# A change to a kernel

A Trainium2 kernel in raw Bass. Each change is traced through the code before it is run; then its result is given, and at the end why.

## The inputs

From the reference program:

~~~python
D_MODEL = 1024
BATCH = 1
SEQ = 256
DEPTH = 2
A_HEADS = 8
A_HEAD_DIM = 64
A_WIDTH = A_HEADS * A_HEAD_DIM
MOBA_BLOCK = 256
MOBA_TOPK = 3
MOBA_Q_CHUNK = 64
REL_BUCKETS = 32
REL_MAX_DIST = 128
S5_WIDTH = D_MODEL - A_WIDTH
S5_GROUP = 16
S5_GROUPS = S5_WIDTH // S5_GROUP
S5_STATE = 64
C_HEADS = 8
C_HEAD_DIM = D_MODEL // C_HEADS
C_WIDTH = C_HEADS * C_HEAD_DIM
C_CONV = 4
C_CHUNK = 64
D_FF = 4 * D_MODEL
N_EVEN = (DEPTH + 1) // 2
N_ODD = DEPTH // 2
DN_ALPHA = (2 * DEPTH) ** 0.25
DN_BETA = (8 * DEPTH) ** -0.25
LN_EPS = 1e-5
RMS_EPS = 1e-6
L2_EPS = 1e-6
NEG_INF = -1e30
kernel_name = 'moba_s5_gated_deltanet_deepnorm_hybrid'
~~~

The reference program's inputs, by name, type and shape:

~~~text
x: float32 [1, 256, 1024]
rel_table: float32 [32, 8]
ev_w_in: float32 [1, 1024, 2048]
ev_w_out: float32 [1, 1024, 1024]
s5_lambda_re: float32 [1, 32, 64]
s5_lambda_im: float32 [1, 32, 64]
s5_b_re: float32 [1, 32, 64, 16]
s5_b_im: float32 [1, 32, 64, 16]
s5_c_re: float32 [1, 32, 16, 64]
s5_c_im: float32 [1, 32, 16, 64]
s5_d: float32 [1, 512]
s5_log_dt: float32 [1, 32]
s5_w_glu: float32 [1, 512, 512]
s5_b_glu: float32 [1, 512]
od_w_in: float32 [1, 1024, 4112]
od_conv_w: float32 [1, 4, 3072]
od_a_log: float32 [1, 8]
od_dt_bias: float32 [1, 8]
od_norm_w: float32 [1, 128]
od_w_out: float32 [1, 1024, 1024]
ln_mix_g: float32 [2, 1024]
ln_mix_b: float32 [2, 1024]
mlp_w1: float32 [2, 1024, 4096]
mlp_w2: float32 [2, 4096, 1024]
ln_ffn_g: float32 [2, 1024]
ln_ffn_b: float32 [2, 1024]
~~~

## The kernel

This version passes the check below. Parts that the changes do not touch are left out, as marked.

~~~python
import math
from contextlib import ExitStack
import concourse.bass as bass
from concourse import mybir
P = 128
SEQ = 256
DM = 1024
TM = SEQ // P
KC = DM // P
NW = 512
AH, AD = 8, 64
AW = AH * AD
SG, SH, SN = 32, 16, 64
SW = SG * SH
NJ = SG // 2
CH, CD, CONV, CK = 8, 128, 4, 64
FF = 4 * DM
FB = FF // NW
# ... lines 19 to 21 left out
BUCKETS = 32
GW = 384
ROUND = 1.5 * 2.0 ** 23
ROUND16 = 1.5 * 2.0 ** 9
TWO_PI = 2 * math.pi
# ... lines 27 to 33 stand in the diff
MLP_B = OD_OUT + 8
SLABS = MLP_B + 8 * FB
C_ID, C_UP, C_SAME, C_NEG, C_LVL = 0, 128, 256, 384, 512
LEVELS = 6
C_CH = C_LVL + LEVELS * P
# ... lines 39 to 45 stand in the diff
    f32, f32r = mybir.dt.float32, mybir.dt.float32r
    ALU, ACT, AX = mybir.AluOpType, mybir.ActivationFunctionType, mybir.AxisListType
    MUL, ADD, SUB, MAX = ALU.mult, ALU.add, ALU.subtract, ALU.max
    ctx = ExitStack()
    with ctx:
        def sb(name, shape, dt=f32):
            return ctx.enter_context(nc.sbuf_tensor(name, shape, dt))
        def sem(name):
            return ctx.enter_context(nc.semaphore(name))
        raw = sb("raw", [P, RAW, 2, NW])
        whi = sb("whi", [P, SPL, 2, NW], f32r)
        wlo = sb("wlo", [P, SPL, 2, NW], f32r)
# ... lines 58 to 63 left out
        cst = sb("cst", [P, C_W])
# ... lines 65 to 69 left out
        ps = ctx.enter_context(nc.psum_tensor("ps", [P, 8, NW], f32))
# ... lines 71 to 83 left out
        A = Carve()
        uT, qT, kT = A(4, SEQ), A(4, SEQ), A(4, SEQ)
        vrow = A(TM, AW)
        bias = A(AH, GW)
        tab33 = A(AH, rows=BUCKETS + 1)
        att_s, att_p, att_pt = A(GW), A(GW), A(GW)
        hot, biasrow = att_s[0:BUCKETS + 1], att_p[0:AH]
        att_nm, att_sum, att_rs = A(2 * AH), A(TM, AH), A(TM, AH)
        prow = A(P, rows=104)
        yT, zs = A(4, SEQ), A(4, SEQ)
        early1 = stage[:, 1].rearrange("p a b -> p (a b)")
        lamr, lami, lrd, th, nn, rr, den, s1 = (early1[0:NJ, P * k:P * k + P] for k in range(8))
        s2, aim, ar1, t16 = (yT.rearrange("p a b -> p (a b)")[0:NJ, P * k:P * k + P] for k in range(4))
        par16 = zs.rearrange("p a b -> p (a b)")[0:NJ, 0:5 * P].rearrange("p (a b) -> p a b", a=5)
        ldt = A(2, rows=NJ)
# ... lines 99 to 105 stand in the diff
        cT = A(2, 4, P)
# ... lines 107 to 112 stand in the diff
        convT = A(24, SEQ)
        kTd, qTd, vTd = convT[:, 0:8, :], convT[:, 8:16, :], convT[:, 16:24, :]
        gate = A(TM, DM)
        dv, kw, kdec = A(TM, CH, CD), A(TM, CH, CD), A(TM, CH, CD)
        NT, intraT = A(TM, CH, P), A(TM, CH, P)
        TT = A(TM, CH, P)
        T = vTd.rearrange("p a (b c) -> p (a b) c", b=2).rearrange("p (m h) c -> p m h c", m=TM)
        XX = lnp[:, 0, :].rearrange("p (a b c) -> p a b c", a=2, b=4)
        dec = A(4, P)
        SM = A(24, TM, CH)
# ... lines 123 to 133 left out
        wba = sb("wba", [P, KC, 16])
        nw = sb("nw", [P, CD])
        wbh = sb("wbh", [P, KC, 16], f32r)
        wbl = sb("wbl", [P, KC, 16], f32r)
# ... lines 138 to 141 left out
        loaded = [sem(f"slab_loaded{i}") for i in range(RAW)]
        hi_ready = sem("hi_ready")
        lo_ready = sem("lo_ready")
        slab_used = sem("slab_used")
        s_x, s_cst, s_small, s_lnp = sem("x_loaded"), sem("consts_loaded"), sem("small_loaded"), sem("lnp_loaded")
# ... lines 147 to 153 stand in the diff
        h_row, ht_ps, ht_hi, ht_lo = sem("h_rows"), sem("ht_in_psum"), sem("ht_hi"), sem("ht_lo")
        g_row, t_ps, t_sb = sem("proj_rows"), sem("projT_in_psum"), sem("projT")
        s_tab, s_prow, s_b, s_wba, wb_split = (
# ... lines 157 to 164 stand in the diff
            sem("s5_par"), sem("par_ps"), sem("prow_ps"), sem("bias_ps"), sem("bias_row_sb"))
        params_sb, ph_done, b_padded, b_ps, bT_sb = (
            sem("params_sb"), sem("ph_done"), sem("b_padded"), sem("b_ps"), sem("bT_sb"))
        c_ps, cT_sb, x_ps, y_done, y_sum = (
            sem("c_ps"), sem("cT_sb"), sem("x_ps"), sem("y_done"), sem("y_sum"))
        gelu_hi, gelu_lo, z_ps, z_sig, ssm_rows = (
            sem("gelu_hi"), sem("gelu_lo"), sem("z_ps"), sem("z_sig"), sem("ssm_rows"))
        ssm_hi, ssm_lo, att_sc, att_max, att_exp = (
            sem("ssm_hi"), sem("ssm_lo"), sem("att_sc"), sem("att_max"), sem("att_exp"))
        att_pt_ps, att_pt_sb, att_o, att_rows, conv_done = (
            sem("att_pt_ps"), sem("att_pt_sb"), sem("att_o"), sem("att_rows"), sem("conv_done"))
        sq_done, ss_ps, v_silu, t1_ps, g1_row = (
            sem("sq_done"), sem("ss_ps"), sem("v_silu"), sem("t1_ps"), sem("g1_row"))
        ba_ps, ba_sb, gate_exp, cum_ps, cum_exp = (
            sem("ba_ps"), sem("ba_sb"), sem("gate_exp"), sem("cum_ps"), sem("cum_exp"))
        g_ready, dec_in, dec_ready, norm_in, norm_out = (
            sem("g_ready"), sem("dec_in"), sem("dec_ready"), sem("norm_in"), sem("norm_out"))
        kk_ps, nt_ready, rows_ps, rows_sb, nt_ps = (
            sem("kk_ps"), sem("nt_ready"), sem("rows_ps"), sem("rows_sb"), sem("nt_ps"))
        xx_ready, tx_ps, t_done, wt_ps, wt_sb = (
            sem("xx_ready"), sem("tx_ps"), sem("t_done"), sem("wt_ps"), sem("wt_sb"))
        v_ps, vnew_done, kv_ps, s_ready, o2_ps = (
            sem("v_ps"), sem("vnew_done"), sem("kv_ps"), sem("s_ready"), sem("o2_ps"))
        o2_sb, o_sum, o_sq, rms_in, rms_out = (
            sem("o2_sb"), sem("o_sum"), sem("o_sq"), sem("rms_in"), sem("rms_out"))
        o_rows = sem("o_rows")
# ... lines 191 to 195 left out
        def in_slab(w, col, k):
            return w[256 * k:256 * k + 256, col:col + NW].rearrange("(a p) n -> p a n", p=P)
        EV_COLS = [3 * AW, 0, AW, 2 * AW]
        OD_COLS = [DM, DM + NW, 0, NW, 2 * DM, 2 * DM + NW, 3 * DM, 3 * DM + NW]
        def hi(act, s, i=0):
            act.wait_ge(loaded[s % RAW], 16 * (s // RAW + 1) + 16 * i)
            if s >= SPL:
                act.wait_ge(slab_used, s - SPL + 1 + 8 * i)
            act.activation(whi[:, s % SPL], raw[:, s % RAW], ACT.Copy).then_inc(hi_ready, 1)
        def lo(dve, s, i=0):
            dve.wait_ge(hi_ready, s + 1 + 8 * i)
            dve.tensor_tensor(wlo[:, s % SPL], raw[:, s % RAW], whi[:, s % SPL].bitcast(f32),
                              SUB).then_inc(lo_ready, 1)
        def slab_product(pe, s, banks, left, k0, first, last, i=0):
            lh, ll = left
            pe.wait_ge(lo_ready, s + 1 + 8 * i)
            q = s % SPL
            for m in range(TM):
                for kk in range(2):
                    rows = slice(m * P, m * P + P)
                    o = ps[:, banks[m], :]
                    a, b = first and kk == 0, last and kk == 1
                    pe.matmul(o, lh[:, k0 + kk, rows], whi[:, q, kk, :], start=a, stop=False)
                    pe.matmul(o, lh[:, k0 + kk, rows], wlo[:, q, kk, :], start=False, stop=False)
                    ins = pe.matmul(o, ll[:, k0 + kk, rows], whi[:, q, kk, :], start=False, stop=b)
            ins.then_inc(slab_used, 1)
            return ins
        NT_PAIR = KC // 2
        def xt_transposes(pe, r, banks, srcs=KC // 2, src=None, wait=None):
# ... lines 225 to 231 left out
        XT = {"x": 0, "att": 4, "ln0": 6, "ln1": 10, "gdn": 14, "ln2": 18}
        def xt_upper(act, r, banks, n=4, dst=0):
            for q in range(n):
                act.wait_ge(xt_ps, XT[r] + q + 1)
                act.activation(xh[:, dst + 2 * q:dst + 2 * q + 2, :],
                               ps[:, banks[q], :].rearrange("p (a b) -> p a b", a=2),
                               ACT.Copy).then_inc(xt_hi, 1)
        def xt_lower(dve, r, banks, n=4, dst=0):
            for q in range(n):
                dve.wait_ge(xt_hi, XT[r] + q + 1)
                dve.tensor_tensor(xl[:, dst + 2 * q:dst + 2 * q + 2, :],
                                  ps[:, banks[q], :].rearrange("p (a b) -> p a b", a=2),
                                  xh[:, dst + 2 * q:dst + 2 * q + 2, :].bitcast(f32),
# ... lines 245 to 251 stand in the diff
                    ins = dve.bn_stats(lns[:, m, j, :], xrow[:, m, j * NW:j * NW + NW])
                chain(ins)
                chain(dve.bn_aggr(lnm[:, m, :], lns[:, m, :, :]))
                chain(dve.tensor_scalar(lnr[:, m:m + 1], lnm[:, m, 1:2], LN_EPS, None, ADD))
# ... lines 256 to 260 left out
        def ln_apply(dve, r, chain):
            dve.wait_ge(s_lnp, 32 * (r + 1))
            for m in range(TM):
                dve.wait_ge(ln_rstd, 2 * r + m + 1)
                chain(dve.tensor_scalar(xrow[:, m, :], xrow[:, m, :], lnm[:, m, 0:1],
                                        lnr[:, m:m + 1], SUB, MUL))
                chain(dve.tensor_tensor(xrow[:, m, :], xrow[:, m, :], lnp[:, 0, :], MUL))
                dve.tensor_tensor(xrow[:, m, :], xrow[:, m, :], lnp[:, 1, :], ADD).then_inc(ln_done, 1)
        @block.sync
        def _(sp):
            def load(s, src, i=0):
                if s >= RAW:
                    sp.wait_ge(lo_ready, s - RAW + 1 + 8 * i)
                sp.dma_start(raw[:, s % RAW], src).then_inc(loaded[s % RAW], 16)
            def load_row(s, w, row, col, i=0):
                load(s, w[bass.ds(row, 256), bass.ds(col, NW)].rearrange("(a p) n -> p a n", p=P), i)
            for m in range(TM):
                sp.dma_start(xrow[:, m, :], x[0, m * P:m * P + P, :]).then_inc(s_x, 16)
# ... lines 279 to 289 stand in the diff
                    load(base + k, in_slab(w1, 0, k))
                with sp.Fori(0, FB - 1) as j:
                    for k in range(4):
                        load_row(base + 4 + k, w1, 256 * k, NW * j + NW, j)
                    for n in range(2):
                        for k in range(2):
                            load_row(base + 8 + 2 * n + k, w2, NW * j + 256 * k, NW * n, j)
                for n in range(2):
                    for k in range(2):
                        load(base + 8 * FB - 4 + 2 * n + k, in_slab(w2, NW * n, 2 * (FB - 1) + k))
            mlp_loads(MLP_A, 0)
# ... lines 301 to 313 left out
            def chain(ins):
                n[0] += 1
                ins.then_inc(s, 1)
                eng.wait_ge(s, n[0])
            return chain
        def inverse_step(dve, lev, b, chain):
# ... lines 320 to 322 left out
            dve.tensor_tensor(t, t, ps[:, 2, :].rearrange("p (a b) -> p a b", a=4), SUB)
            dve.tensor_tensor(tt, tt, ps[:, 3, :].rearrange("p (a b) -> p a b", a=4), SUB).then_inc(t_done, 1)
        @block.gpsimd
# ... lines 326 to 343 stand in the diff
                pool.tensor_tensor(ts_, rough[1], fine[0], MUL)
                chain(pool.tensor_tensor(tt, rough[0], fine[1], MUL))
# ... lines 346 to 362 stand in the diff
                    pool.tensor_tensor(stage[:, 0, m, :], stage[:, 0, m, :], stage[:, 0, m, :],
                                       MUL).then_inc(h_row, 1)
            with pool.Fori(0, FB) as j:
# ... lines 366 to 377 left out
            with pool.Fori(0, FB) as j:
                squares(1, j)
# ... lines 380 to 405 stand in the diff
            act.wait_ge(s5_ang, 1)
# ... lines 407 to 410 left out
            for s in range(1, 4):
                hi(act, s)
# ... lines 413 to 415 left out
            for off, c0, n in ((P, 0, P), (0, P, SEQ)):
                act.dma_start(bias[:, :, c0:c0 + n],
# ... lines 418 to 424 stand in the diff
            def rows_out(g, dst):
                for m in range(TM):
                    act.wait_ge(slab_used, EV_IN + 4 * g + 4)
                    act.activation(dst[:, m, :], ps[:, 4 + m, :], ACT.Copy).then_inc(g_row, 1)
            def transposed_out(g, dst, scale):
# ... lines 430 to 451 stand in the diff
                if h >= 1:
                    act.wait_ge(att_pt_ps, h)
                for m in range(TM):
                    c0, n = (0, P) if m == 0 else (P, SEQ)
# ... lines 456 to 462 left out
                act.activation(att_pt, ps[:, 5, 0:GW], ACT.Copy).then_inc(att_pt_sb, 1)
            xt_upper(act, "att", (4, 5), n=2)
            for c in range(4):
# ... lines 466 to 479 stand in the diff
                    act.dma_start(lnp[:, k, :], w.unsqueeze(0).to_broadcast([P, DM])).then_inc(s_lnp, 16)
            lnp_load(ln_mix_g[0], ln_mix_b[0])
            ln_sqrt(act, 0)
            for s in range(MLP_A, MLP_A + 4):
                hi(act, s)
            xt_upper(act, "ln0", (4, 5, 6, 7))
            act.wait_ge(ln_done, TM * 1)
            lnp_load(ln_ffn_g[0], ln_ffn_b[0])
            def relu(layer, i=0, j0=0):
                base = (MLP_A, MLP_B)[layer] + 8 * j0 + (0 if j0 else 4)
                for m in range(TM):
                    act.wait_ge(slab_used, base + 8 * i)
                    act.activation(stage[:, 0, m, :], ps[:, 4 + m, :], ACT.Relu).then_inc(h_relu, 1)
            def ht_upper(layer, i=0, j0=0):
                for q in range(2):
                    act.wait_ge(ht_ps, 2 * (FB * layer + j0) + q + 1 + 2 * i)
                    act.activation(fh[:, 2 * q:2 * q + 2, :],
                                   ps[:, 6 + q, :].rearrange("p (a b) -> p a b", a=2),
                                   ACT.Copy).then_inc(ht_hi, 1)
# ... lines 499 to 528 left out
            def od_rows_out(g):
# ... lines 530 to 532 left out
                for m in range(TM):
                    act.wait_ge(slab_used, OD_IN + 4 * g + 4)
                    if g < 6:
                        act.activation(stage[:, g % 2, m, :], ps[:, b + m, :], ACT.Copy).then_inc(g1_row, 1)
# ... lines 537 to 563 left out
            for b in range(4):
                act.wait_ge(wt_ps, b + 1)
                act.activation(WT[:, b // 2, 4 * (b % 2):4 * (b % 2) + 4, :],
                               ps[:, 4 + b, :].rearrange("p (a b) -> p a b", a=4), ACT.Copy).then_inc(wt_sb, 1)
            for m in range(TM):
# ... lines 569 to 571 left out
                act.activation(obuf, psq(6, 2), ACT.Copy).then_inc(o2_sb, 1)
# ... lines 573 to 590 left out
        def _(dve):
# ... lines 592 to 627 left out
            dve.tensor_tensor(par16[:, 4, :], rr, par16[:, 3, :], SUB).then_inc(s5_par, 1)
# ... lines 629 to 634 left out
            def perp(k):
                return par[:, k, :].unsqueeze(2).to_broadcast([P, NJ, 32])
            tv = cst[:, C_T:C_T + 32].unsqueeze(1).to_broadcast([P, NJ, 32])
            chain(dve.tensor_tensor(ph, perp(3), tv, MUL))
            for step in range(2):
                chain(dve.tensor_scalar(pr, ph, ROUND, ROUND, ADD, SUB))
                chain(dve.tensor_tensor(ph, ph, pr, SUB))
                if step == 0:
                    chain(dve.tensor_tensor(pr, perp(4), tv, MUL))
                    chain(dve.tensor_tensor(ph, ph, pr, ADD))
            dve.sem_inc(ph_done, 1)
# ... lines 646 to 655 stand in the diff
                dve.tensor_tensor(btmp, coef(1), b1, MUL)
                chain(dve.tensor_tensor(btm2, coef(2), b2, MUL))
                for g in range(2):
                    rows = slice(SN * g, SN * g + SN)
# ... lines 660 to 665 stand in the diff
            dve.tensor_copy(cT[:, 0].rearrange("p b c -> p (b c)"), psq(0))
            dve.tensor_scalar(cT[:, 1].rearrange("p b c -> p (b c)"), psq(1), -1.0, None, MUL).then_inc(cT_sb, 1)
            def rotate(q):
                tc, ts_ = tcos[:, q % 2], tsin[:, q % 2]
# ... lines 670 to 718 stand in the diff
                dve.reduce_max(att_nm[:, 2 * h:2 * h + 1], ps[:, 4, 0:P], AX.X)
# ... lines 720 to 729 stand in the diff
            dve.wait_ge(att_exp, AH)
# ... lines 731 to 737 left out
            xt_lower(dve, "att", (4, 5), n=2)
# ... lines 739 to 752 stand in the diff
                lo(dve, s)
            xt_lower(dve, "ln0", (4, 5, 6, 7))
            def ht_lower(layer, i=0, j0=0):
                for q in range(2):
                    dve.wait_ge(ht_hi, 2 * (FB * layer + j0) + q + 1 + 2 * i)
                    dve.tensor_tensor(fl[:, 2 * q:2 * q + 2, :],
                                      ps[:, 6 + q, :].rearrange("p (a b) -> p a b", a=2),
                                      fh[:, 2 * q:2 * q + 2, :].bitcast(f32), SUB).then_inc(ht_lo, 1)
            def mlp(base, layer):
                for k in range(4, 8):
                    lo(dve, base + k)
                with dve.Fori(0, FB - 1) as j:
                    lo(dve, base + 8, j)
# ... lines 766 to 786 left out
            def conv(g):
                dve.wait_ge(t1_ps, g + 1)
                c0 = OD_COLS[g] // P
                for tap in range(CONV - 1, -1, -1):
                    d = CONV - 1 - tap
                    for c in range(4):
                        w = params[:, 24 * tap + c0 + c:24 * tap + c0 + c + 1]
                        src = ps[:, 2 + c // 2, (c % 2) * SEQ:(c % 2) * SEQ + SEQ - d]
# ... lines 795 to 810 left out
            dve.tensor_scalar(sm[W1], sm[E1], 1.0, None, ADD).then_inc(ba_sb, 1)
# ... lines 812 to 830 left out
            dve.sem_inc(norm_in, 1)
            dve.wait_ge(cum_ps, 1)
            chain(dve.tensor_copy(sm[GC], ps[:, 1, 32:48].rearrange("p (a b) -> p a b", a=2)))
            dve.tensor_tensor(sm[EKD], ps[:, 1, 48:64].rearrange("p (a b) -> p a b", a=2), sm[GC],
                              SUB).then_inc(ba_sb, 1)
            negm = cst[:, C_NEG:C_NEG + P]
            dve.wait_ge(norm_out, 3)
            for b in range(4):
# ... lines 839 to 852 left out
                dve.sem_inc(nt_ready, 1)
# ... lines 854 to 881 left out
            for n in range(4):
# ... lines 883 to 887 left out
                if n < 3:
# ... lines 889 to 893 left out
                    if n:
                        dve.tensor_tensor(s4, s4, kv, ADD).then_inc(s_ready, 1)
                    else:
                        dve.tensor_copy(s4, kv).then_inc(s_ready, 1)
                if n % 2:
# ... lines 899 to 905 left out
                    dve.sem_inc(o_sum, 1)
# ... lines 907 to 920 left out
            for s in range(OD_OUT + 4, OD_OUT + 8):
                lo(dve, s)
            ln_stats(dve, 2, chain)
            ln_apply(dve, 2, chain)
            for s in range(MLP_B, MLP_B + 4):
                lo(dve, s)
            xt_lower(dve, "ln2", (4, 5, 6, 7))
            mlp(MLP_B, 1)
            ln_stats(dve, 3, chain)
            ln_apply(dve, 3, chain)
# ... lines 931 to 940 stand in the diff
                if g >= 1:
                    pe.wait_ge(t_sb, g)
                for c in range(4):
                    for m in range(TM):
# ... lines 945 to 951 stand in the diff
            pe.transpose(ps[:, 0, 128:232], prow, ident[0:104, 0:104]).then_inc(prow_ps, 1)
            pe.wait_ge(s_tab, 32)
            pe.wait_ge(pool_ch, 1)
            pe.matmul(ps[0:AH, 1, 0:GW], tab33, hot, start=True, stop=True).then_inc(bias_ps, 1)
            pe.wait_ge(s5_par, 1)
            for k in range(5):
                ins = pe.transpose(ps[:, 0, NJ * k:NJ * k + NJ], par16[:, k, :], ident[0:NJ, 0:NJ])
# ... lines 959 to 980 stand in the diff
                    pe.wait_ge(cT_sb, 1)
                else:
                    pe.wait_ge(rot_ready, q)
                c = q // 2
                for jj in range(2):
                    i = 2 * (q % 2) + jj
                    rows = slice(32 * i, 32 * i + 32)
                    for r in range(2):
                        ins = pe.matmul(ps[:, jj, r * SEQ:r * SEQ + SEQ], bT[rows, r, c, :], uT[rows, c, :],
                                        start=True, stop=True)
# ... lines 991 to 1018 stand in the diff
            def scores(h):
# ... lines 1020 to 1022 left out
                flip = cst[:, C_FLIP:C_FLIP + P]
                pe.matmul(ps[:, 4, 0:P], flip, bias[:, h, 0:P], start=True, stop=False)
                pe.matmul(ps[:, 4, 0:P], qT[r, c, 0:P], kT[r, c, 0:P], start=False, stop=True)
                pe.matmul(ps[:, 4, P:GW], flip, bias[:, h, P:GW], start=True, stop=False)
                pe.matmul(ps[:, 4, P:GW], qT[r, c, P:SEQ], kT[r, c, :], start=False, stop=True).then_inc(att_sc, 1)
            def weighted(h):
# ... lines 1029 to 1034 left out
                pe.wait_ge(att_pt_sb, h + 1)
                v = slice(h * AD, h * AD + AD)
# ... lines 1037 to 1056 stand in the diff
                    pe.matmul(o, whi[:, q, kk, cols], fh[:, k, :], start=k == 0, stop=False)
                    pe.matmul(o, whi[:, q, kk, cols], fl[:, k, :], start=False, stop=False)
                    ins = pe.matmul(o, wlo[:, q, kk, cols], fh[:, k, :], start=False, stop=k == 3)
            ins.then_inc(z_ps, 1)
            pe.sem_inc(slab_used, 2)
            def out_product(base, r):
# ... lines 1063 to 1071 stand in the diff
                pe.wait_ge(xt_lo, XT[name] + 4)
            norm_transposes(0, "ln0")
            def hidden_slabs(base, ks, i=0):
                for k in ks:
                    slab_product(pe, base + k, (4, 5), left_x, 2 * (k % 4), k % 4 == 0, k % 4 == 3, i)
            def hidden_transposes(layer, i=0, j0=0):
                b = FB * layer + j0
# ... lines 1079 to 1081 left out
                for c in range(4):
                    for m in range(TM):
                        ins = pe.transpose(ps[:, 6 + c // 2, (c % 2) * SEQ + m * P:(c % 2) * SEQ + m * P + P],
# ... lines 1085 to 1087 left out
            def down(base, layer, i=0, j0=0, first=False, last=False):
                pe.wait_ge(ht_lo, 2 * (FB * layer + j0 + 1) + 2 * i)
# ... lines 1090 to 1094 left out
            def mlp(base, layer):
                r = 2 * layer + 1
                hidden_slabs(base, range(4))
                def step(i, j0, first):
                    pe.wait_ge(h_relu, TM * (FB * layer + j0 + 1) + TM * i)
# ... lines 1100 to 1110 left out
            pe.wait_ge(wb_split, 2)
# ... lines 1112 to 1134 left out
            one = cst[:, C_ONE:C_ONE + 1]
# ... lines 1136 to 1142 left out
            for g in range(8):
                od_project(g)
                if 1 <= g <= 6:
                    od_transposes(g - 1)
# ... lines 1147 to 1152 stand in the diff
                pe.matmul(ps[:, 1, 32 + 8 * m:40 + 8 * m], up, gr, start=True, stop=True)
                pe.matmul(ps[:, 1, 48 + 8 * m:56 + 8 * m], same, gr, start=True, stop=True)
                for c in range(2):
                    n = 2 * m + c
                    ins = pe.matmul(ps[:, 1, 64 + 8 * n:72 + 8 * n], cst[:, C_CH + c * P:C_CH + c * P + P], gr,
# ... lines 1158 to 1250 left out
            pe.wait_ge(xt_lo, XT["gdn"] + 4)
# ... lines 1252 to 1254 left out
def constant_tile():
# ... lines 1256 to 1260 left out
    c[:, C_UP:C_UP + P] = same & (i <= j)
    c[:, C_SAME:C_SAME + P] = same
    c[:, C_NEG:C_NEG + P] = np.where(same & (i <= j), 0.0, NEG)
    for lev in range(LEVELS):
        b = 2 ** lev
        c[:, C_LVL + lev * P:C_LVL + lev * P + P] = (i // (2 * b) == j // (2 * b)) & (i // b % 2 == 1) & (j // b % 2 == 0)
    for n in range(2):
        c[:, C_CH + n * P:C_CH + n * P + P] = i // CK == n
    c[:, C_T:C_T + 16] = np.arange(16)
# ... lines 1270 to 1275 stand in the diff
    d = 255 - np.arange(GW)
    n = np.maximum(d, 0)
    exact = BUCKETS // 2
    nf = np.maximum(n, 1).astype(np.float32)
    large = exact + (np.log(nf / np.float32(exact)) / np.float32(math.log(128 / exact)) * (BUCKETS - exact)).astype(np.int32)
    bucket = np.where(n < exact, n, np.minimum(large, BUCKETS - 1))
    h = np.zeros((BUCKETS + 1, GW), np.float32)
    h[np.where(d >= 0, bucket, BUCKETS), np.arange(GW)] = 1.0
    return h
_INS = ['x', 'rel_table', 'ev_w_in', 'ev_w_out', 's5_lambda_re', 's5_lambda_im', 's5_b_re', 's5_b_im',
# ... lines 1286 to 1296 left out
    given = {n: inputs[n] for n in _INS} | {"consts": constant_tile(), "onehot": bucket_rows()}
# ... lines 1298 to 1307 left out
~~~

## The check

Each version is built for the chip and then run in the instruction-level simulator with its race detector on. The run must end, and the outputs must be finite and agree with the reference within bounds. A version can fail by a data race, a semaphore race, a deadlock, NaN or inf, wrong values, a read of memory that it has not written, or a refusal by the build. The simulator fills memory that was never written with NaN and refuses most reads of bytes that still belong to an earlier tile.

## Change 1, to the kernel above

~~~diff
--- before.py
+++ after.py
@@ -27,7 +27,7 @@
 PI_A, PI_B = 6.28125, 1.9350051879882812e-3
 PI_C = TWO_PI - PI_A - PI_B
 RAW, SPL = 8, 4
-EV_IN, GLU, EV_OUT = 0, 16, 18
+EV_IN, EV_OUT, GLU = 0, 16, 20
 MLP_A = 26
 OD_IN = MLP_A + 8 * FB
 OD_OUT = OD_IN + 32
@@ -39,7 +39,8 @@
 C_T = C_CH + 2 * P
 C_ONE = C_T + 32
 C_FLIP = C_ONE + 2
-C_W = C_FLIP + P
+C_PAR = C_FLIP + P
+C_W = C_PAR + 2
 def build(nc, x, rel_table, ev_w_in, ev_w_out, lam_re, lam_im, b_re, b_im, c_re, c_im, s5_d,
           log_dt, w_glu, b_glu, od_w_in, conv_w, a_log, dt_bias, norm_w, od_w_out,
           ln_mix_g, ln_mix_b, mlp_w1, mlp_w2, ln_ffn_g, ln_ffn_b, consts, onehot, out):
@@ -99,7 +100,9 @@
         par = A(5, NJ)
         ph, pr = A(NJ, 32), A(NJ, 32)
         sint, cost = A(NJ, 32), A(NJ, 32)
-        bre, bim, btmp, btm2 = A(NJ, SH), A(NJ, SH), A(NJ, SH), A(NJ, SH)
+        bre, bim, btmp, btm2 = (vrow.rearrange("p a b -> p (a b)")[:, 256 * k:256 * k + 256]
+                                .rearrange("p (a b) -> p a b", a=NJ) for k in range(4))
+        craw = kT.rearrange("p a b -> p (a b)")[:, 0:2 * 4 * SN].rearrange("p (a b c) -> p a b c", a=2, b=4)
         bpad = lnp[:, 0, :].rearrange("p (a b c) -> p a b c", a=2, b=NJ)
         bT = A(2, 4, P)
         cpad = lnp[:, 1, :].rearrange("p (a b c) -> p a b c", a=2, b=4)
@@ -107,6 +110,8 @@
         tcos, tsin, ttmp = A(2, 2, SEQ), A(2, 2, SEQ), A(2, SEQ)
         pa, pb, pc, pd = A(2, SEQ), A(2, SEQ), A(2, SEQ), A(2, SEQ)
         gre, gim = A(2, SEQ), A(2, SEQ)
+        hre, him = A(2, SEQ), A(2, SEQ)
+        sre, sim = (v.rearrange("p a b -> p (a b)").rearrange("p (a b) -> p a b", a=2) for v in (pr, ph))
         params = sb("params", [P, 104])
         half_pi = sb("half_pi", [P, 1])
         A = Carve()
@@ -147,7 +152,7 @@
         s_bias_in, s_bias_out = sem("bias_rows_stored"), sem("bias_loaded")
         s_out = sem("out_stored")
         s_l1 = sem("layer1_small_loaded")
-        s_zero, s_cp = sem("pads_cleared"), sem("c_padded")
+        s_zero, s_c, c_padded, s_ident = sem("pads_cleared"), sem("c_loaded"), sem("c_padded"), sem("ident_loaded")
         dve_ch, act_ch, pool_ch = sem("dve_chain"), sem("act_chain"), sem("pool_chain")
         xt_ps, xt_hi, xt_lo = sem("xt_in_psum"), sem("xt_hi"), sem("xt_lo")
         ln_var, ln_rstd, ln_done = sem("ln_var"), sem("ln_rstd"), sem("ln_done")
@@ -157,8 +162,8 @@
             sem("s_tab"), sem("s_prow"), sem("s_b"), sem("s_wba"), sem("wb_split"))
         tab_ready, phases_ready, rot_ready, rot_done, scan_done = (
             sem("tab_ready"), sem("phases_ready"), sem("rot_ready"), sem("rot_done"), sem("scan_done"))
-        unrot_half, unrot_dve, him_ready, hre_ready, h_relu = (
-            sem("unrot_half"), sem("unrot_dve"), sem("him_ready"), sem("hre_ready"), sem("h_relu"))
+        unrot_sin, unrot_cos, states_ready, h_relu = (
+            sem("unrot_sin"), sem("unrot_cos"), sem("states_ready"), sem("h_relu"))
         t_init, gate_w, s5_dt, s5_ang, s5_mag = (
             sem("t_init"), sem("gate_w"), sem("s5_dt"), sem("s5_ang"), sem("s5_mag"))
         s5_par, par_ps, prow_ps, bias_ps, bias_row_sb = (
@@ -245,7 +250,7 @@
                                   SUB).then_inc(xt_lo, 1)
         def ln_stats(dve, r, chain):
             for m in range(TM):
-                dve.wait_ge(slab_used, (EV_OUT + 8, MLP_A + 8 * FB, OD_OUT + 8, MLP_B + 8 * FB)[r])
+                dve.wait_ge(slab_used, (GLU + 6, MLP_A + 8 * FB, OD_OUT + 8, MLP_B + 8 * FB)[r])
                 chain(dve.scalar_tensor_tensor(xrow[:, m, :], xrow[:, m, :], ALPHA, psq(2 * m, 2),
                                                MUL, ADD))
                 for j in range(2):
@@ -279,11 +284,14 @@
             for g in range(4):
                 for k in range(4):
                     load(EV_IN + 4 * g + k, in_slab(ev_w_in[0], EV_COLS[g], k))
+            for n in range(2):
+                for k in range(2):
+                    load(EV_OUT + 2 * n + k, in_slab(ev_w_out[0], n * NW, k))
             for k in range(2):
                 load(GLU + k, in_slab(w_glu[0], 0, k))
             for n in range(2):
-                for k in range(4):
-                    load(EV_OUT + 4 * n + k, in_slab(ev_w_out[0], n * NW, k))
+                for k in range(2):
+                    load(GLU + 2 + 2 * n + k, in_slab(ev_w_out[0], n * NW, 2 + k))
             def mlp_loads(base, layer):
                 w1, w2 = mlp_w1[layer], mlp_w2[layer]
                 for k in range(4):
@@ -326,18 +334,26 @@
         def _(pool):
             chain = chained(pool, pool_ch)
             chain(pool.memset(tab33[BUCKETS:BUCKETS + 1, :], NEG))
-            chain(pool.memset(cpad.rearrange("p a b c -> p (a b c)"), 0.0))
-            pool.sem_inc(s_zero, 1)
             chain(pool.memset(bpad.rearrange("p a b c -> p (a b c)"), 0.0))
             chain(pool.memset(half_pi[:, :], math.pi / 2))
             pool.sem_inc(s_zero, 1)
+            pool.wait_ge(s_cst, 32)
+            pool.wait_ge(s_c, 32)
+            for r in range(2):
+                for g in range(2):
+                    ins = pool.tensor_scalar(cpad[:, r, :, SN * g:SN * g + SN], craw[:, r],
+                                             cst[:, C_PAR + g:C_PAR + g + 1], None, MUL)
+            ins.then_inc(c_padded, 1)
             def tables(q):
                 j, t = 2 * q, q % 2
                 fine = [v[:, j:j + 2, 0:16].unsqueeze(2).to_broadcast([P, 2, 16, 16]) for v in (cost, sint)]
                 rough = [v[:, j:j + 2, 16:32].unsqueeze(3).to_broadcast([P, 2, 16, 16]) for v in (cost, sint)]
                 tc, ts_, tt = [v.rearrange("p j (a b) -> p j a b", a=16) for v in (tcos[:, t], tsin[:, t], ttmp)]
+                if q:
+                    pool.wait_ge(tab_ready, q)
                 if q >= 2:
-                    pool.wait_ge(hre_ready, q - 1)
+                    pool.wait_ge(unrot_cos, q - 1)
+                    pool.wait_ge(unrot_sin, q - 1)
                 pool.tensor_tensor(tc, rough[0], fine[0], MUL)
                 chain(pool.tensor_tensor(tt, rough[1], fine[1], MUL))
                 chain(pool.tensor_tensor(tc, tc, tt, SUB))
@@ -346,17 +362,15 @@
                 pool.tensor_tensor(ts_, ts_, tt, ADD).then_inc(tab_ready, 1)
             pool.wait_ge(phases_ready, 2)
             tables(0)
+            tables(1)
             for q in range(NJ // 2):
-                pool.wait_ge(rot_ready, q + 1)
-                pool.tensor_tensor(pa, pa, pb, ADD)
-                pool.tensor_tensor(pc, pc, pd, SUB).then_inc(rot_done, 1)
-                if q + 1 < NJ // 2:
-                    tables(q + 1)
                 pool.wait_ge(scan_done, q + 1)
-                pool.tensor_tensor(pb, tsin[:, q % 2], gim, MUL).then_inc(unrot_half, 1)
-                chain(pool.tensor_tensor(pc, tsin[:, q % 2], gre, MUL))
-                pool.wait_ge(unrot_dve, 2 * q + 1)
-                pool.tensor_tensor(pd, pd, pc, ADD).then_inc(him_ready, 1)
+                if q:
+                    pool.wait_ge(states_ready, q)
+                pool.tensor_tensor(sre, tsin[:, q % 2], gim, MUL)
+                pool.tensor_tensor(sim, tsin[:, q % 2], gre, MUL).then_inc(unrot_sin, 1)
+                if q + 2 < NJ // 2:
+                    tables(q + 2)
             def squares(layer, i=0, j0=0):
                 for m in range(TM):
                     pool.wait_ge(h_relu, TM * (FB * layer + j0) + m + 1 + TM * i)
@@ -380,26 +394,25 @@
         @block.scalar
         def _(act):
             chain = chained(act, act_ch)
-            act.dma_start(cst[:, :], consts).then_inc(s_cst, 16)
-            act.dma_start(tab33[0:BUCKETS, :], rel_table).then_inc(s_tab, 16)
-            act.dma_start(hot, onehot).then_inc(s_tab, 16)
             act.dma_start(ldt, log_dt[0].rearrange("(j g) -> j g", g=2)).then_inc(s_small, 16)
             act.dma_start(lamr, lam_re[0].rearrange("(j g) n -> j (g n)", g=2)).then_inc(s_small, 16)
             act.dma_start(lami, lam_im[0].rearrange("(j g) n -> j (g n)", g=2)).then_inc(s_small, 16)
+            act.dma_start(cst[:, 0:C_UP], consts[:, 0:C_UP]).then_inc(s_ident, 16)
+            act.dma_start(tab33[0:BUCKETS, :], rel_table).then_inc(s_tab, 16)
+            act.dma_start(hot, onehot).then_inc(s_tab, 16)
+            act.dma_start(cst[:, C_LVL:], consts[:, C_LVL:]).then_inc(s_cst, 16)
             act.dma_start(prow[0:96, :], conv_w[0].rearrange("k (c p) -> (k c) p", p=P)).then_inc(s_prow, 16)
             act.dma_start(prow[96:100, :], s5_d[0].rearrange("(c p) -> c p", p=P)).then_inc(s_prow, 16)
             act.dma_start(prow[100:104, :], b_glu[0].rearrange("(c p) -> c p", p=P)).then_inc(s_prow, 16)
+            for r, src in enumerate((c_re, c_im)):
+                act.dma_start(craw[:, r], src[0].rearrange("(c g) h n -> (g h) c n", g=8)).then_inc(s_c, 16)
+            act.dma_start(bre, b_re[0].rearrange("(j g) n h -> (g n) j h", g=2)).then_inc(s_b, 16)
+            act.dma_start(bim, b_im[0].rearrange("(j g) n h -> (g n) j h", g=2)).then_inc(s_b, 16)
+            act.dma_start(cst[:, C_UP:C_LVL], consts[:, C_UP:C_LVL]).then_inc(s_cst, 16)
             act.dma_start(wba[:, :, :], od_w_in[0][:, 4 * DM:4 * DM + 16].rearrange("(a p) n -> p a n", p=P)).then_inc(s_wba, 16)
             act.dma_start(alog[:, :], a_log.to_broadcast([P, CH])).then_inc(s_l1, 16)
             act.dma_start(dtb[:, :], dt_bias.to_broadcast([P, CH])).then_inc(s_l1, 16)
             act.dma_start(nw[:, :], norm_w.to_broadcast([P, CD])).then_inc(s_l1, 16)
-            act.dma_start(bre, b_re[0].rearrange("(j g) n h -> (g n) j h", g=2)).then_inc(s_b, 16)
-            act.dma_start(bim, b_im[0].rearrange("(j g) n h -> (g n) j h", g=2)).then_inc(s_b, 16)
-            act.wait_ge(s_zero, 1)
-            for r, src in enumerate((c_re, c_im)):
-                for g in range(8):
-                    act.dma_start(cpad[16 * g:16 * g + 16, r, :, SN * (g % 2):SN * (g % 2) + SN],
-                                  src[0].rearrange("(c g) h n -> g h c n", g=8)[g]).then_inc(s_cp, 16)
             act.wait_ge(s_small, 48)
             act.activation(ldt, ldt, ACT.Exp).then_inc(s5_dt, 1)
             hi(act, 0)
@@ -418,7 +431,7 @@
                               bass.AP(tensor=scratch.tensor, offset=off,
                                       ap=[[1, P], [GW, AH], [1, n]])).then_inc(s_bias_out, 16)
             act.wait_ge(ph_done, 1)
-            act.wait_ge(s_zero, 2)
+            act.wait_ge(s_zero, 1)
             act.activation(sint, ph, ACT.Sin, scale=6.283185).then_inc(phases_ready, 1)
             chain(act.activation(pr, ph, ACT.Abs))
             act.activation(cost, pr, ACT.Sin, scale=-6.283185, bias=half_pi[:, 0:1]).then_inc(phases_ready, 1)
@@ -430,22 +443,26 @@
                 act.wait_ge(t_ps, g + 1)
                 act.activation(dst.rearrange("p a b -> p (a b)"), psq(2, 2), ACT.Copy,
                                scale=scale).then_inc(t_sb, 1)
-            act.wait_ge(s_wba, 16)
-            act.activation(wbh[:, :, :], wba[:, :, :], ACT.Copy).then_inc(wb_split, 1)
             rows_out(0, stage[:, 0])
             for s in range(4, 8):
                 hi(act, s)
+            transposed_out(0, uT, 1.0)
+            hi(act, 8)
+            hi(act, 9)
             rows_out(1, stage[:, 1])
-            transposed_out(0, uT, 1.0)
-            for s in range(8, 12):
-                hi(act, s)
+            act.wait_ge(s_wba, 16)
+            act.activation(wbh[:, :, :], wba[:, :, :], ACT.Copy).then_inc(wb_split, 1)
+            hi(act, 10)
+            hi(act, 11)
             transposed_out(1, qT, AD ** -0.5)
+            hi(act, 12)
+            hi(act, 13)
             rows_out(2, stage[:, 0])
-            for s in range(12, 16):
-                hi(act, s)
+            hi(act, 14)
+            hi(act, 15)
             transposed_out(2, kT, 1.0)
             rows_out(3, vrow)
-            for s in range(GLU, GLU + 4):
+            for s in range(EV_OUT, EV_OUT + 4):
                 hi(act, s)
             for h in range(AH):
                 act.wait_ge(att_max, h + 1)
@@ -466,14 +483,16 @@
                 act.wait_ge(y_sum, c + 1)
                 chain(act.activation(yT[:, c, :], yT[:, c, :], ACT.Gelu_apprx_tanh))
                 act.activation(fh[:, c, :], yT[:, c, :], ACT.Copy).then_inc(gelu_hi, 1)
+            for s in range(GLU, GLU + 4):
+                hi(act, s)
             for c in range(4):
                 act.wait_ge(z_ps, 1)
-                act.activation(zs[:, c, :], ps[:, c // 2, (c % 2) * SEQ:(c % 2) * SEQ + SEQ], ACT.Sigmoid,
+                act.activation(zs[:, c, :], ps[:, 6 + c // 2, (c % 2) * SEQ:(c % 2) * SEQ + SEQ], ACT.Sigmoid,
                                bias=params[:, 100 + c:101 + c]).then_inc(z_sig, 1)
             for c in range(4):
                 act.wait_ge(ssm_rows, c + 1)
                 act.activation(xh[:, 4 + c, :], yT[:, c, :], ACT.Copy).then_inc(ssm_hi, 1)
-            for s in range(EV_OUT + 2, EV_OUT + 8):
+            for s in range(GLU + 4, GLU + 6):
                 hi(act, s)
             def lnp_load(g, b):
                 for k, w in enumerate((g, b)):
@@ -646,10 +665,8 @@
             xt_lower(dve, "x", (4, 5, 6, 7))
             for s in range(0, 4):
                 lo(dve, s)
-            dve.wait_ge(wb_split, 1)
-            dve.tensor_tensor(wbl[:, :, :], wba[:, :, :], wbh[:, :, :].bitcast(f32), SUB).then_inc(wb_split, 1)
             dve.wait_ge(s_b, 32)
-            dve.wait_ge(s_zero, 2)
+            dve.wait_ge(s_zero, 1)
             def coef(k):
                 return par[:, k, :].unsqueeze(2).to_broadcast([P, NJ, SH])
             for r, (b1, b2, op) in enumerate(((bre, bim, SUB), (bim, bre, ADD))):
@@ -660,6 +677,8 @@
                     ins = dve.tensor_tensor(bpad[rows, r, :, SH * g:SH * g + SH], btmp[rows], btm2[rows], op)
                 chain(ins)
             dve.sem_inc(b_padded, 1)
+            for s in range(4, 8):
+                lo(dve, s)
             dve.wait_ge(b_ps, 1)
             dve.tensor_copy(bT.rearrange("p a b c -> p (a b c)"), psq(2, 2)).then_inc(bT_sb, 1)
             dve.wait_ge(c_ps, 1)
@@ -670,49 +689,57 @@
                 xre, xim = ps[:, 0:2, 0:SEQ], ps[:, 0:2, SEQ:2 * SEQ]
                 dve.wait_ge(x_ps, q + 1)
                 dve.wait_ge(tab_ready, q + 1)
-                if q >= 1:
-                    dve.wait_ge(y_done, q)
                 dve.tensor_tensor(pa, xre, tc, MUL)
                 dve.tensor_tensor(pb, xim, ts_, MUL)
                 dve.tensor_tensor(pc, xim, tc, MUL)
                 dve.tensor_tensor(pd, xre, ts_, MUL).then_inc(rot_ready, 1)
+                dve.wait_ge(rot_ready, q + 1)
+                dve.tensor_tensor(pa, pa, pb, ADD)
+                dve.tensor_tensor(pc, pc, pd, SUB).then_inc(rot_done, 1)
             def scans(q):
                 dve.wait_ge(rot_done, q + 1)
                 if q >= 1:
-                    dve.wait_ge(him_ready, q)
+                    dve.wait_ge(unrot_sin, q)
                 for jj in range(2):
                     decay = par[:, 0, 2 * q + jj:2 * q + jj + 1].to_broadcast([P, SEQ])
                     dve.tensor_tensor_scan(gre[:, jj, :], decay, pa[:, jj, :], 0.0, MUL, ADD)
                     ins = dve.tensor_tensor_scan(gim[:, jj, :], decay, pc[:, jj, :], 0.0, MUL, ADD)
                 ins.then_inc(scan_done, 1)
                 dve.wait_ge(scan_done, q + 1)
+                tc = tcos[:, q % 2]
+                if q >= 1:
+                    dve.wait_ge(y_done, q)
+                dve.tensor_tensor(hre, tc, gre, MUL)
+                dve.tensor_tensor(him, tc, gim, MUL).then_inc(unrot_cos, 1)
             def unrotate(q):
-                tc = tcos[:, q % 2]
-                dve.tensor_tensor(pd, tc, gim, MUL).then_inc(unrot_dve, 1)
-                dve.tensor_tensor(pa, tc, gre, MUL).then_inc(unrot_dve, 1)
-                dve.wait_ge(unrot_dve, 2 * q + 2)
-                dve.wait_ge(unrot_half, q + 1)
-                dve.tensor_tensor(pa, pa, pb, SUB).then_inc(hre_ready, 1)
-            def pair(q):
-                rotate(q)
-                scans(q)
-                unrotate(q)
+                dve.wait_ge(unrot_cos, q + 1)
+                dve.wait_ge(unrot_sin, q + 1)
+                dve.tensor_tensor(hre, hre, sre, SUB)
+                dve.tensor_tensor(him, him, sim, ADD).then_inc(states_ready, 1)
             def skip_sum(c):
                 dve.wait_ge(y_done, 2 * c + 2)
                 dve.scalar_tensor_tensor(yT[:, c, :], uT[:, c, :], params[:, 96 + c:97 + c],
                                          ps[:, 6 + c % 2, 0:SEQ], MUL, ADD).then_inc(y_sum, 1)
-            for s in range(4, 10):
-                lo(dve, s)
-            pair(0)
+            lo(dve, 8)
+            lo(dve, 9)
+            rotate(0)
+            scans(0)
             lo(dve, 10)
             lo(dve, 11)
-            pair(1)
-            for s in range(12, 16):
-                lo(dve, s)
-            pair(2)
+            rotate(1)
+            unrotate(0)
+            lo(dve, 12)
+            lo(dve, 13)
+            scans(1)
+            rotate(2)
+            unrotate(1)
+            lo(dve, 14)
+            lo(dve, 15)
+            scans(2)
+            rotate(3)
             skip_sum(0)
-            pair(3)
-            for s in range(GLU, GLU + 4):
+            unrotate(2)
+            for s in range(EV_OUT, EV_OUT + 4):
                 lo(dve, s)
             def head(h):
                 dve.wait_ge(att_sc, h + 1)
@@ -720,10 +747,14 @@
                 chain(dve.reduce_max(att_nm[:, 2 * h + 1:2 * h + 2], ps[:, 4, P:GW], AX.X))
                 dve.tensor_scalar(att_nm[:, 2 * h:2 * h + 2], att_nm[:, 2 * h:2 * h + 2], -1.0, None,
                                   MUL).then_inc(att_max, 1)
-            for q in range(4, 8):
-                head(2 * (q - 4))
-                pair(q)
-                head(2 * (q - 4) + 1)
+            for q in range(3, 8):
+                scans(q)
+                if q < 7:
+                    head(2 * (q - 3))
+                    rotate(q + 1)
+                unrotate(q)
+                if q < 7:
+                    head(2 * (q - 3) + 1)
                 if q % 2 == 0:
                     skip_sum(q // 2 - 1)
             skip_sum(3)
@@ -739,14 +770,18 @@
             for c in range(4):
                 dve.wait_ge(gelu_hi, c + 1)
                 dve.tensor_tensor(fl[:, c, :], yT[:, c, :], fh[:, c, :].bitcast(f32), SUB).then_inc(gelu_lo, 1)
+            for s in range(GLU, GLU + 4):
+                lo(dve, s)
             for c in range(4):
                 dve.wait_ge(z_sig, c + 1)
                 dve.tensor_tensor(yT[:, c, :], yT[:, c, :], zs[:, c, :], MUL).then_inc(ssm_rows, 1)
             for c in range(4):
                 dve.wait_ge(ssm_hi, c + 1)
                 dve.tensor_tensor(xl[:, 4 + c, :], yT[:, c, :], xh[:, 4 + c, :].bitcast(f32), SUB).then_inc(ssm_lo, 1)
-            for s in range(EV_OUT + 2, EV_OUT + 8):
+            for s in range(GLU + 4, GLU + 6):
                 lo(dve, s)
+            dve.wait_ge(wb_split, 1)
+            dve.tensor_tensor(wbl[:, :, :], wba[:, :, :], wbh[:, :, :].bitcast(f32), SUB).then_inc(wb_split, 1)
             ln_stats(dve, 0, chain)
             ln_apply(dve, 0, chain)
             for s in range(MLP_A, MLP_A + 4):
@@ -931,10 +966,10 @@
         @block.tensor
         def _(pe):
             left_x, left_f = (xh, xl), (fh, fl)
-            def project(g):
-                if g >= 1:
+            def project(g, ks=range(4)):
+                if g >= 1 and ks[0] == 0:
                     pe.wait_ge(g_row, TM * g)
-                for k in range(4):
+                for k in ks:
                     slab_product(pe, EV_IN + 4 * g + k, (4, 5), left_x, 2 * k, k == 0, k == 3)
             def transpose_rows(g):
                 pe.wait_ge(g_row, TM * (g + 1))
@@ -945,7 +980,7 @@
                         ins = pe.transpose(ps[:, 2 + c // 2, (c % 2) * SEQ + m * P:(c % 2) * SEQ + m * P + P],
                                            stage[:, g % 2, m, c * P:c * P + P], ident)
                 ins.then_inc(t_ps, 1)
-            pe.wait_ge(s_cst, 16)
+            pe.wait_ge(s_ident, 16)
             pe.wait_ge(s_x, 16 * TM)
             xt_transposes(pe, "x", (4, 5, 6, 7), src=xrow)
             pe.wait_ge(s_prow, 48)
@@ -959,22 +994,23 @@
             ins.then_inc(par_ps, 1)
             pe.wait_ge(xt_lo, 4)
             project(0)
+            project(1, (0, 1))
+            transpose_rows(0)
+            project(1, (2, 3))
             pe.wait_ge(b_padded, 1)
+            pe.wait_ge(t_sb, 1)
             for r in range(2):
                 for c in range(4):
                     ins = pe.transpose(ps[:, 2 + r, c * P:c * P + P],
                                        bpad[:, r, 4 * c:4 * c + 4, :].rearrange("p a b -> p (a b)"), ident)
             ins.then_inc(b_ps, 1)
-            pe.wait_ge(s_cp, 256)
+            pe.wait_ge(c_padded, 1)
             pe.wait_ge(bias_row_sb, 1)
             pe.wait_ge(params_sb, 1)
             for r in range(2):
                 for c in range(4):
                     ins = pe.transpose(ps[:, r, c * P:c * P + P], cpad[:, r, c, :], ident)
             ins.then_inc(c_ps, 1)
-            project(1)
-            pe.wait_ge(bT_sb, 1)
-            transpose_rows(0)
             def inputs(q):
                 if q == 0:
                     pe.wait_ge(t_sb, 1)
@@ -991,28 +1027,29 @@
                 ins.then_inc(x_ps, 1)
             def outputs(q):
                 c = q // 2
-                pe.wait_ge(hre_ready, q + 1)
-                pe.wait_ge(him_ready, q + 1)
+                pe.wait_ge(states_ready, q + 1)
                 if c >= 2:
                     pe.wait_ge(y_sum, c - 1)
                 for jj in range(2):
                     i = 2 * (q % 2) + jj
                     o = ps[32 * i:32 * i + 32, 6 + c % 2, 0:SEQ]
-                    pe.matmul(o, cT[:, 0, c, 32 * i:32 * i + 32], pa[:, jj, :], start=True, stop=False)
-                    ins = pe.matmul(o, cT[:, 1, c, 32 * i:32 * i + 32], pd[:, jj, :], start=False, stop=True)
+                    pe.matmul(o, cT[:, 0, c, 32 * i:32 * i + 32], hre[:, jj, :], start=True, stop=False)
+                    ins = pe.matmul(o, cT[:, 1, c, 32 * i:32 * i + 32], him[:, jj, :], start=False, stop=True)
                 ins.then_inc(y_done, 1)
+            project(2, (0, 1))
             inputs(0)
-            project(2)
+            inputs(1)
+            project(2, (2, 3))
+            pe.wait_ge(bT_sb, 1)
             transpose_rows(1)
-            inputs(1)
+            inputs(2)
             outputs(0)
-            project(3)
+            project(3, (0, 1))
+            outputs(1)
+            project(3, (2, 3))
             transpose_rows(2)
-            outputs(1)
-            inputs(2)
+            inputs(3)
             outputs(2)
-            inputs(3)
-            outputs(3)
             pe.wait_ge(g_row, TM * 4)
             pe.wait_ge(t_sb, 3)
             pe.wait_ge(s_bias_out, 32)
@@ -1037,20 +1074,25 @@
                 pe.matmul(ps[:, 2, v], att_pt[:, 0:P], vrow[:, 0, v], start=True, stop=True)
                 pe.matmul(ps[:, 3, v], att_pt[:, P:2 * P], vrow[:, 0, v], start=True, stop=False)
                 pe.matmul(ps[:, 3, v], att_pt[:, 2 * P:GW], vrow[:, 1, v], start=False, stop=True).then_inc(att_o, 1)
-            for q in range(4, 8):
-                h = 2 * (q - 4)
+            for q in range(3, 7):
+                h = 2 * (q - 3)
                 scores(h)
-                inputs(q)
+                inputs(q + 1)
                 weighted(h)
                 scores(h + 1)
                 outputs(q)
                 weighted(h + 1)
+            outputs(7)
             pe.wait_ge(att_rows, TM)
             xt_transposes(pe, "att", (4, 5), srcs=2, src=stage[:, 1])
+            pe.wait_ge(xt_lo, XT["ln0"])
+            for n in range(2):
+                for k in range(2):
+                    slab_product(pe, EV_OUT + 2 * n + k, (n, 2 + n), left_x, 2 * k, k == 0, False)
             pe.wait_ge(gelu_lo, 4)
             pe.wait_ge(lo_ready, GLU + 2)
             for c in range(4):
-                o = ps[:, c // 2, (c % 2) * SEQ:(c % 2) * SEQ + SEQ]
+                o = ps[:, 6 + c // 2, (c % 2) * SEQ:(c % 2) * SEQ + SEQ]
                 cols = slice(c * P, c * P + P)
                 for k in range(4):
                     q, kk = (GLU + k // 2) % SPL, k % 2
@@ -1063,9 +1105,10 @@
                 for n in range(2):
                     for k in range(4):
                         slab_product(pe, base + 4 * n + k, (n, 2 + n), left_x, 2 * k, k == 0, k == 3)
-            pe.wait_ge(xt_lo, XT["ln0"])
             pe.wait_ge(ssm_lo, 4)
-            out_product(EV_OUT, 0)
+            for n in range(2):
+                for k in range(2):
+                    slab_product(pe, GLU + 2 + 2 * n + k, (n, 2 + n), left_x, 4 + 2 * k, False, k == 1)
             def norm_transposes(r, name):
                 pe.wait_ge(ln_done, TM * (r + 1))
                 xt_transposes(pe, name, (4, 5, 6, 7), src=xrow)
@@ -1147,6 +1190,7 @@
                 if 3 <= g <= 6:
                     lengths(g - 3)
             up, same = cst[:, C_UP:C_UP + P], cst[:, C_SAME:C_SAME + P]
+            pe.wait_ge(s_cst, 32)
             pe.wait_ge(g_ready, 1)
             for m in range(TM):
                 gr = sm[GR][:, m, :]
@@ -1270,6 +1314,8 @@
     c[:, C_T + 16:C_T + 32] = 16 * np.arange(16)
     c[:, C_ONE:C_ONE + 2] = 1.0
     c[:, C_FLIP:C_FLIP + P] = i + j == P - 1
+    for n in range(2):
+        c[:, C_PAR + n:C_PAR + n + 1] = i // SH % 2 == n
     return c
 def bucket_rows():
     import numpy as np
~~~

### Trace

1. The diff, hunk by hunk.
- Slab numbers: EV_OUT 16, GLU 20.
- `C_PAR` adds two columns to `cst`.
- `bre..btm2` move into `vrow`; `craw` goes in `kT`; `hre/him` are new; `sre/sim` lie over `pr/ph`.
- Semaphores: `s_c`, `c_padded`, `s_ident`, `unrot_sin`, `unrot_cos` and `states_ready` are new.
- `ln_stats` waits GLU+6; slab loads are reordered.
- Pool: the `cpad` memset is replaced by four masked multiplies; tables run one pair ahead.
- ACT: the `cst` load is split in three; conversions are interleaved.
- DVE: rotate, scans and unrotate are staggered.
- PE: projections are split, the output product is in two halves, and GLU uses banks 6 and 7.
- `constant_tile` fills C_PAR.

2. Does the new `cpad` cover every byte? Its layout is [P,2,4,128]. The g=0 product writes columns 0..63 and g=1 writes 64..127, for both r. The mask is `i // SH % 2 == n`: partitions 0..15 keep the left half and 16..31 the right, as the old `SN * (g % 2)` did. `craw` is 2*4*64 = 512 columns, inside the 1024 of `kT`. Pool waits `s_c` 32 and `s_cst` 32, so both inputs have landed. All operands are SBUF, legal for Pool. Covered.

3. Do the overlays collide? `bre..btm2` use 4*256 = 1024 columns, the size of `vrow`; `rows_out(3)` writes it after slab 15, well after `b_padded` gated PE. `kT` is written after `t_ps` 3, behind PE's `c_padded` wait. `sre/sim` are 512 columns each, the size of `pr/ph`; ACT reads those for Sin, Abs and cosine, and Pool first waits `phases_ready` 2. Space: four 256-column buffers leave and two 512-column buffers arrive, so that exchange is even. No collision.

4. The S5 pipeline, first trips. `tables(0)` and `tables(1)` fill both slots. `rotate(0)` needs `x_ps` 1 and `tab_ready` 1; `scans(0)` raises `scan_done` and `unrot_cos` to 1; Pool raises `unrot_sin` to 1. `tables(2)` waits `unrot_cos` 1 and `unrot_sin` 1, so slot 0 is free. `rotate(1)` overwrites `pa` after `scan_done` 1. `unrotate(0)` gives `states_ready` 1, which lets Pool overwrite `sre` at q=1. `scans(1)` waits `unrot_sin` 1 and, before writing `hre`, `y_done` 1 from `outputs(0)`. Each reuse has its wait.

5. Can this order deadlock? `inputs(1)` waits `rot_ready` 1, which needs nothing of PE after `inputs(0)`. `project(2,(2,3))` needs lo 10 and 11, placed after `scans(0)`, which has no `y_done` wait. ACT's `transposed_out(1)` then gets `t_ps` 2, hi 12 and 13 follow, and DVE takes them after `unrotate(0)`. `project(3,(0,1))` needs `g_row` 6 from `rows_out(2)`, placed after hi 13. `outputs(1)` needs `states_ready` 2, before lo 14. `inputs(3)` needs `rot_ready` 3, reached before lo 14. Middle trip q=4: `scans(4)` needs `y_done` 4 from `outputs(3)`, before `weighted(1)`. Last trip: `scans(7)` needs `y_done` 7 from `outputs(6)`, the last in the PE loop; `outputs(7)` follows `unrotate(7)`. `outputs(6)` needs `y_sum` 2, given at DVE q=4. No cycle.

6. Slab slots and banks. Slabs 16..19 use SPL slots 0..3; GLU 20 and 21 use 0 and 1; 22 and 23 use 2 and 3; 24 and 25 use 0 and 1. hi(20) waits `slab_used` 17, and hi(24) waits 21 after ACT passed `z_ps`. Thus the early `pe.sem_inc(slab_used, 2)` cannot free slot 0 while GLU matmuls run. The halves accumulate in banks 0..3; GLU starts its own groups in 6 and 7, after `gelu_lo` shows the last `skip_sum` read. The second half passes first=False and last at k==1. `has_written` bits of banks 0..3 are untouched between. The total is 26 = GLU+6. These numbers agree.

7. `wbl` moves late: DVE waits `wb_split` 1, PE waits 2 before use. Closed.

8. The split of `cst`. Before, one DMA filled all of it, and PE's `pe.wait_ge(s_cst, 16)` stood before every transpose. Now PE starts with `pe.wait_ge(s_ident, 16)`, covering only columns 0..127. The remainder is `cst[:, C_LVL:]` and `cst[:, C_UP:C_LVL]`, each adding 16 to `s_cst`. Who reads these columns?
- Pool: C_PAR, after `s_cst` 32.
- PE: C_FLIP and C_ONE, after `c_padded`, hence after Pool's wait; C_UP, C_SAME and C_CH, after its own wait of 32.
- DVE: C_NEG and the C_LVL columns later, and first `tv = cst[:, C_T:C_T + 32]`, read by `chain(dve.tensor_tensor(ph, perp(3), tv, MUL))`.

9. What orders that DVE read after the C_LVL DMA? `par` comes through `par_ps` from PE. PE has by then waited `s_ident`, `s_x`, `s_prow`, `s_tab`, `pool_ch` 1 and `s5_par`, none of which is the C_LVL load's own semaphore. `pool_ch` 1 is the first memset, ahead of Pool's `s_cst` wait. DVE's own `s_zero` wait comes after `ph_done`. Before the change, the chain PE `s_cst` 16 to `par_ps` ordered the read; the edit removed that edge.

10. Could another DMA's semaphore stand in? `s_tab` and `s_prow` are neighbours on ACT's queue. The Trainium skill's DMA page states that completion is not FIFO per issuing engine, so queue order alone may not settle the C_LVL transfer. The lines between `s5_par` and `perp` are left out. The diff changes none of them, and the printed old code raises `s_cst` only to 16. A surviving wait of 16 would now face two DMAs in flight on one semaphore, which the same page warns can mix their counts; no such wait is printed.

11. Weighing. Slots, banks, aliases and staggered waits close. The suspected access is DVE's read of C_T against the ACT-queue write of `cst[:, C_LVL:]`: the printed path has no `s_cst` wait between them. The expected report is unordered access to SBUF; a hidden wait of 16 would make it a semaphore fault instead. The forecast is a data race.

Verdict before the run: it fails with a data race (chance of passing: 27 in 100).

### Result

The version failed with a semaphore race.

~~~text
SemaphoreRace: PE (I-3182) increments semaphore 110:slab_used from 20 to 22 and is not ordered after Activation (I-789)'s wait for it >= 19, which can be met by PE (I-3118) (incremented it to 19) and also by this update: on hardware the wait may pass after either.
~~~

## Trying a fix

The message orders PE's `pe.sem_inc(slab_used, 2)`, 20 to 22, against the Activation wait for 19. That wait is `hi(22)`: 22 - SPL + 1. The change moved GLU to 20 and put `hi` for slabs 20 to 23 just before the `z_ps` wait, while slabs 16 to 19 feed PE. PE's `lo_ready` wait of GLU + 2 shows only that `hi(21)` has passed. The increment is a sequencer instruction, so it can also run before the earlier matmuls have finished raising the count. `hi(23)`, waiting for 20, is exposed alike. The repair must order the increment after those 20 counted increments; a PE wait directly before it does that without tying PE to ACT's progress. Step 9's unordered DVE read of C_T is separate and only suspected; a wait on both `s_cst` loads would rule it out.

~~~diff
--- before.py
+++ after.py
@@ -655,4 +655,5 @@
                 return par[:, k, :].unsqueeze(2).to_broadcast([P, NJ, 32])
             tv = cst[:, C_T:C_T + 32].unsqueeze(1).to_broadcast([P, NJ, 32])
+            dve.wait_ge(s_cst, 32)
             chain(dve.tensor_tensor(ph, perp(3), tv, MUL))
             for step in range(2):
@@ -1101,4 +1102,5 @@
                     ins = pe.matmul(o, wlo[:, q, kk, cols], fh[:, k, :], start=False, stop=k == 3)
             ins.then_inc(z_ps, 1)
+            pe.wait_ge(slab_used, GLU)
             pe.sem_inc(slab_used, 2)
             def out_product(base, r):
~~~

Twenty slab increments precede the new PE wait, so it can end, and the added 2 then comes after every increment that the waits for 19 and 20 count. Slab 22 still raises the count to 23 and the total stays 26. The DVE wait needs two loads that ACT issues before any printed wait, so it closes no cycle. The main risk is a second fault in left-out lines, such as an old `s_cst` wait of 16. A pass is likely. Chance of passing: 77 in 100.

The patched version passed the check.

The run confirms that both hunks together pass; the patched version was not run on a chip. The `slab_used` hunk, the second in the diff, cures the reported fault, and PE gives up only running on past `sem_inc` while slabs 18 and 19 finish. "The repair must order the increment after those 20 counted increments" is too strict: ordering it after ACT's waits for 19 and 20 would also do. No run tested either hunk alone. "Step 9's unordered DVE read" guesses at left-out lines, since no message reports it. Its count of 32 also waits for C_UP to C_LVL, which that read does not need.

## Why change 1 failed

The Trainium skill's PSUM page says that a sequencer instruction waits only for dispatch of earlier matmuls. With only slabs up to 17 counted, the early 2 would let `hi` 22 overwrite slot 2 of `whi` while slab 18 is still read, so a chip could be harmed too; not run. Before the change, ACT's `for s in range(GLU, GLU + 4)` loop stood ahead of gelu, and `gelu_lo` put the increment behind its waits.

The trace in hindsight. Step 6 went wrong. It wrote "hi(20) waits `slab_used` 17" and "hi(24) waits 21 after ACT passed `z_ps`", then took the early `sem_inc` for harmless. It tested only slot 0 and skipped the slot waits of `hi` 22 and 23, which precede `z_ps` in ACT's program. It asked whether the increment frees slot 0 during the GLU matmuls, not whether it can come before the EV_OUT matmuls complete. Step 11's "Slots, banks, aliases and staggered waits close" is therefore false for the slots.

The failure forecast held, but not its kind. Steps 8 to 11 looked to C_T. The old edge through PE's `s_cst` wait is indeed gone, as step 9 says, but step 11's data race rested on printed lines alone and no run reported it. The patched version adds a DVE wait there, so its pass does not show whether the read lacked order.

To carry over. When conversions move past a handshake, list every slot wait against each bare `sem_inc` on the same count, and check that an increment which the wait does not count is ordered after the wait or after the increments that the wait counts, for instance by a wait in front of it or by attaching it to the matmul that completes.
